# A change to a kernel

A Trainium2 kernel in Tile. Each change is traced through the code before it is run; then its result is given, and at the end why.

## The inputs

From the reference program:

~~~python
D_MODEL = 1024
BATCH = 1
SEQ = 256
DEPTH = 2
PLE_DIM = 256
DIFF_HEADS = 8
DIFF_HEAD_DIM = 64
DIFF_V_DIM = 2 * DIFF_HEAD_DIM
MLA_HEADS = 8
MLA_Q_RANK = 384
MLA_KV_RANK = 256
MLA_NOPE_DIM = 64
MLA_ROPE_DIM = 32
MLA_V_DIM = 64
ROPE_THETA = 10000.0
REL_BUCKETS = 32
REL_MAX_DIST = 128
DENSE_FF = 2816
N_EXPERTS = 8
TOP_K = 2
EXPERT_FF = 3584
EXPERT_BLOCK = 128
Q_BLOCK = 128
EPS = 1e-5
DEEPNORM_ALPHA = (2.0 * DEPTH) ** 0.25
DEEPNORM_BETA = (8.0 * DEPTH) ** -0.25
N_DENSE = (DEPTH + 1) // 2
N_MOE = DEPTH // 2
DIFF_Q_COLS = DIFF_HEADS * 2 * DIFF_HEAD_DIM
DIFF_K_COLS = DIFF_HEADS * 2 * DIFF_HEAD_DIM
DIFF_V_COLS = DIFF_HEADS * DIFF_V_DIM
GATE_COLS = 2 * D_MODEL
IN_SIZES = (DIFF_Q_COLS, DIFF_K_COLS, DIFF_V_COLS, MLA_Q_RANK, MLA_KV_RANK, MLA_ROPE_DIM, GATE_COLS)
IN_SPLIT_IDX = [sum(IN_SIZES[:j + 1]) for j in range(len(IN_SIZES) - 1)]
IN_COLS = sum(IN_SIZES)
kernel_name = "hybrid_diffattn_mla_gated_moe_deepnorm"
~~~

The reference program's inputs, by name, type and shape:

~~~text
x: float32 [1, 256, 1024]
p: float32 [2, 1, 256, 256]
positions: int32 [1, 256]
rel_bias_table: float32 [32, 8]
w_in: float32 [2, 1024, 5792]
b_gate: float32 [2, 2048]
lambda_q1: float32 [2, 64]
lambda_k1: float32 [2, 64]
lambda_q2: float32 [2, 64]
lambda_k2: float32 [2, 64]
diff_subln_g: float32 [2, 128]
mla_q_norm_g: float32 [2, 384]
w_uq: float32 [2, 384, 768]
mla_kv_norm_g: float32 [2, 256]
w_ukv: float32 [2, 256, 1024]
w_branch_diff: float32 [2, 1024, 1024]
w_branch_mla: float32 [2, 512, 1024]
w_out: float32 [2, 1024, 1024]
ln_mix_g: float32 [2, 1024]
ln_mix_b: float32 [2, 1024]
dense_w1: float32 [1, 1024, 2816]
dense_w3: float32 [1, 1024, 2816]
dense_w2: float32 [1, 2816, 1024]
router_w: float32 [1, 1024, 8]
expert_w1: float32 [1, 8, 1024, 3584]
expert_w3: float32 [1, 8, 1024, 3584]
expert_w2: float32 [1, 8, 3584, 1024]
w_ple_gate: float32 [2, 1024, 1024]
w_ple_proj: float32 [2, 256, 1024]
ln_ffn_g: float32 [2, 1024]
ln_ffn_b: float32 [2, 1024]
~~~

## The kernel

This version passes the check below. Parts that the changes do not touch are left out, as marked.

~~~python
import contextlib
import math
import numpy as np
import concourse.bass as bass
import concourse.tile as tile
from concourse import mybir
from concourse.masks import make_identity
F32 = mybir.dt.float32
F32R = mybir.dt.float32r
BF16 = mybir.dt.bfloat16
I32 = mybir.dt.int32
U32 = mybir.dt.uint32
# ... lines 13 to 15 left out
PSUM = bass.MemoryType.PSUM
D = 1024
T = 256
DEPTH = 2
KC = D // 128
H = 8
FF = 2816
NE = 8
EF = 3584
EPS = 1e-5
ALPHA = (2.0 * DEPTH) ** 0.25
NEG = -1e30
MLA_SCALE = 96.0 ** -0.5
MAGIC = 12582912.0
RSQRT_MAGIC = float(0x5F3759DF - (1 << 22) - (1 << 30))
C_DQ, C_DK, C_DV, C_CQ, C_G = 0, 1024, 2048, 3072, 3744
BLK = (slice(0, 128), slice(128, 384))
MM_BUFS = 4
RAW_BUFS = 4
# ... lines 35 to 44 stand in the diff
        m, e = math.frexp(x)
        p = math.ldexp(round(math.ldexp(m, bits)), e - bits)
        out.append(p)
        x -= p
    return out
def shape_consts():
    inv = np.power(10000.0, -(np.arange(16, dtype=np.float64) / 16.0)).astype(np.float32)
    b = np.arange(32)
    big = 2.0 ** 30
    n = np.arange(0, 4096)
    large = 16 + (np.log(np.maximum(n, 1).astype(np.float32) / np.float32(16))
                  / np.float32(math.log(8.0)) * np.float32(16)).astype(np.int32)
    bucket = np.where(n < 16, n, np.minimum(large, 31))
    lo = np.array([np.min(n[bucket == i]) for i in b], np.float64)
    hi = np.array([np.max(n[bucket == i]) for i in b], np.float64)
    lo[0], hi[31] = -big, big
    c = np.zeros((128, 18), np.float32)
    c[:, 0] = np.tile(lo, 4)
    c[:, 1] = np.tile(hi, 4)
    c[:, 2:18] = inv[None, :]
    return c
class Net:
    def __init__(self, tc, ins, consts, out, tap=None):
        self.tc, self.nc, self.i, self.c, self.out = tc, tc.nc, ins, consts, out
        self.rsum = {}
        self.hold, self.first = [], []
        self.ready = []
        self.xp, self.turn, self.width = None, 0, 1024
        self.mh = 3
        self.tap = tap or (lambda name, ap: None)
    def fetch(self, src, a, b):
        if self.xp is not None and self.turn % (RAW_BUFS + XRAW_BUFS) < XRAW_BUFS:
            raw = self.xp.tile([128, 2048], F32, name="raw", tag="xraw", bufs=XRAW_BUFS)
        else:
            raw = self.wp.tile([128, 2048], F32, name="raw", tag="raw", bufs=RAW_BUFS)
        self.turn += 1
        self.nc.sync.dma_start(raw[:, :a * b].rearrange("p (a b) -> p a b", a=a), src)
        return raw
    def parts(self, raw, a, b, lo=None):
        nc = self.nc
        hi = self.wp.tile([128, 2048], F32R, name="whi", tag="whi", bufs=HI_BUFS)
        lo = self.wp.tile([128, 2048], F32R, name="wlo", tag="wlo", bufs=LO_BUFS) if lo is None else lo
        step = max(1, self.width // b) * b
        for c0 in range(0, a * b, step):
            s = slice(c0, min(c0 + step, a * b))
            self.latest = nc.scalar.copy(hi[:, s], raw[:, s])
            with self.after(self.hold.pop() if self.hold else None):
                nc.vector.tensor_tensor(lo[:, s], raw[:, s], hi[:, s], op=OP.subtract)
        return [[t[:, k * b:(k + 1) * b] for k in range(a)] for t in (hi, lo)]
    def stream(self, src, a, b):
        return self.parts(self.fetch(src, a, b), a, b)
    @staticmethod
    def rows(w, k0, nk, c0, ncol):
        return w[k0 * 128:(k0 + nk) * 128, c0:c0 + ncol].rearrange("(k p) n -> p k n", p=128)
    def mm3(self, ps, sh, sl, mh, ml, first, last):
        mm = self.nc.tensor.matmul
        mm(ps, sh, ml, start=first, stop=False)
        mm(ps, sh, mh, start=False, stop=False)
        mm(ps, sl, mh, start=False, stop=last)
    def after(self, i):
        return self.tc.issue_after(i.ins) if i else contextlib.nullcontext()
    def split(self, hi, lo, src):
        self.nc.scalar.copy(hi, src)
        self.nc.vector.tensor_tensor(lo, src, hi, op=OP.subtract)
    def rsqrt(self, y, s, n, d):
# ... lines 110 to 114 left out
        for _ in range(3):
# ... lines 116 to 121 left out
    def start(self):
        nc, cp, i = self.nc, self.cp, self.i
        self.x = cp.tile([128, 2, D], F32, name="x")
        nc.sync.dma_start(self.x[:, 0], i["x"][0, 0:128, :])
        self.ident = cp.tile([128, 128], F32, name="ident")
        make_identity(nc, self.ident)
# ... lines 128 to 135 left out
        self.rw = cp.tile([128, KC, NE], F32, name="rw")
        for r0, nr, nm in ((0, 6, "mla_q_norm_g"), (6, 4, "mla_kv_norm_g"), (10, 2, "diff_subln_g")):
            nc.sync.dma_start(vec[r0:r0 + nr], i[nm].rearrange("l (a p) -> (l a) p", p=128))
    def vectors(self):
        nc, cp, i = self.nc, self.cp, self.i
        pv = self.ap.tile([128, 512], F32, name="pv", tag="at")
        nc.tensor.transpose(pv[:, :12], self.vec, self.ident[:12, :12])
# ... lines 143 to 146 left out
        for c0 in (0, 256):
            nc.gpsimd.affine_select(out=self.mask[:, c0:c0 + 128], in_=self.mask[:, c0:c0 + 128],
                                    pattern=[[-1, 128]], compare_op=OP.is_ge, fill=NEG, base=0,
                                    channel_multiplier=1)
    def lambdas(self):
        nc, cp, i = self.nc, self.cp, self.i
        lam = self.mp.tile([128, 2, 2, 2, 64], F32, name="lam", tag="ed", bufs=2)
        for a, nm in enumerate(("lambda_q1", "lambda_q2", "lambda_k1", "lambda_k2")):
            src = i[nm]
# ... lines 156 to 170 left out
    def rope_tables(self):
        nc, cp, i = self.nc, self.cp, self.i
        with self.tc.tile_pool(name="rope", reuse_waits="tile", bufs=1) as rp:
            cst = self.cst
            pi = rp.tile([128, 2], I32, name="pi")
            nc.sync.dma_start(pi, i["positions"].rearrange("o (t p) -> p (o t)", p=128))
            pf = rp.tile([128, 2], F32, name="pf")
            nc.vector.tensor_copy(pf, pi)
            ang = rp.tile([128, 2, 16], F32, name="ang")
            for tb in range(2):
                nc.vector.tensor_scalar(ang[:, tb], cst[:, 2:18], pf[:, tb:tb + 1], None, op0=OP.mult)
            kk, n0, n1 = (rp.tile([128, 2, 16], F32, name=nm) for nm in ("kk", "n0", "n1"))
# ... lines 183 to 197 left out
            nearest(kk, ang, 1.0 / tau)
            add(ang, kk, -pt[0])
            for n in (1, 2):
                add(ang, n0, p0[n])
                add(ang, n1, p1[n])
                add(ang, kk, -pt[n])
            nearest(kk, ang, 1.0 / tau)
            for n in range(3):
                add(ang, kk, -pt[n])
# ... lines 207 to 209 left out
            nc.vector.scalar_tensor_tensor(kk, ang, -1.0, ang, op0=OP.mult, op1=OP.min)
            nc.vector.tensor_scalar(kk, kk, math.pi / 2.0, None, op0=OP.add)
            nc.scalar.activation(self.cs[:, 0], kk, AF.Sin)
        self.tap("cs", self.cs)
    def bias_start(self):
# ... lines 215 to 222 left out
        parts = self.bparts = []
        for n in range(3):
# ... lines 225 to 229 left out
            parts.append(q)
        ptot = 256 + 64 + 32 + 1
        ih_, fh_ = (bp.tile([128, 768], F32, name=nm, tag="ed", bufs=2) for nm in ("bpi", "bpf"))
# ... lines 233 to 249 left out
    def bias_unit(self, u):
        nc, bp, fl = self.nc, self.mp, self.bpos
        lo, hi = self.cst[:, 0:1], self.cst[:, 1:2]
        qb, ng, k0, g0 = (0, 32, 320, 8 * u) if u < 4 else (1, 64, 256, 8 * (u - 4))
# ... lines 254 to 258 left out
        nc.vector.tensor_scalar(mx, d, lo, hi, op0=OP.max, op1=OP.min)
        nc.vector.tensor_tensor(oh, d, mx, op=OP.is_equal)
        ps = self.ap.tile([128, 512], F32, name="bps", tag="at")
# ... lines 262 to 267 left out
        if u in (3, 11):
            for c0 in ((0,) if u == 3 else (256,)):
                nc.gpsimd.affine_select(out=self.bias[:, :, c0:c0 + 128], in_=self.bias[:, :, c0:c0 + 128],
                                        pattern=[[0, H], [-1, 128]], compare_op=OP.is_ge, fill=NEG, base=0,
                                        channel_multiplier=1)
    def transpose_x(self, tb, cs=(0, 1)):
        nc = self.nc
        for k0 in (4 * c for c in cs):
            ps = self.ap.tile([128, 4, 128], F32, name="xps", tag="at")
            for k in range(4):
                nc.tensor.transpose(ps[:, k, :], self.x[:, tb, (k0 + k) * 128:(k0 + k + 1) * 128], self.ident)
            self.split(self.xh[:, k0:k0 + 4, tb * 128:(tb + 1) * 128],
                       self.xl[:, k0:k0 + 4, tb * 128:(tb + 1) * 128], ps)
    def new_xt(self):
        self.x2 = self.tp.tile([128, KC, 2, T], F32R, name="x2", tag="x2")
        self.xh, self.xl = self.x2[:, :, 0], self.x2[:, :, 1]
    def load_gb(self, nm, l, pool, **kw):
        t = pool.tile([128, 2, D], F32, name="gb", **kw)
        return self.fill_gb(nm, l, t)
    def fill_gb(self, nm, l, t):
        for n, k in enumerate("gb"):
            s = self.i[f"{nm}_{k}"]
            self.nc.gpsimd.dma_start(t[:, n], bass.AP(tensor=s.tensor, offset=s.offset + l * D, ap=[[0, 128], [1, D]]))
        return t[:, 0], t[:, 1]
    def finish_load(self):
        self.last = self.load_gb("ln_ffn", 1, self.mp, tag="g", bufs=2)
    def finish(self):
        g, b = self.last
        self.fu = self.mp.tile([128, 2, D], F32, name="fu", tag="g", bufs=2)
        for tb in range(2):
            self.ln_start(tb, g, self.fu)
        self.ln_root(0, 2)
        for tb in range(2):
# ... lines 301 to 308 left out
        self.nc.vector.scalar_tensor_tensor(xv, xv, f, ps, op0=OP.mult, op1=OP.add,
                                            accum_out=self.rsum[tb][:, c:c + 1])
    def layernorm(self, tb, g, b, u, after):
        self.ln_start(tb, g, u)
        with self.after(self.first[1] if self.first else None):
            self.ln_root(tb)
        for c in range(2):
# ... lines 316 to 318 left out
            after(tb, c)
    def ln_start(self, tb, g, u, tag="mh"):
# ... lines 321 to 323 left out
        nm = sp.tile([128, 1], F32, name="lnm", bufs=2)
# ... lines 325 to 327 left out
        w = self.mp.tile([128, D], BF16, name="lnw", tag=tag, bufs=self.mh if tag == "mh" else 2)
        nc.vector.tensor_scalar(nm, s[:, 0:1], s[:, 1:2], -1.0 / D, op0=OP.add, op1=OP.mult)
        with self.after(self.first[0] if tb and self.first else None):
            nc.scalar.activation(w, r, AF.Square, bias=nm, accum_out=self.lv[:, tb:tb + 1])
        nc.vector.scalar_tensor_tensor(u[:, tb], r, nm, g, op0=OP.add, op1=OP.mult)
    def ln_root(self, tb, n=1):
        self.rsqrt(self.ly[:, tb:tb + n], self.lv[:, tb:tb + n], n, D)
    def ln_scale(self, tb, b, u, c, out=None):
# ... lines 336 to 339 left out
    def xs(self, ps, hv, lv, k0, nk, tb, ntot, lhs):
        s = slice(tb * 128, (tb + 1) * 128)
        for k in range(nk):
            kk = k0 + k
# ... lines 344 to 348 left out
    def wide(self, ps, hv, lv, a, nk, x2):
        mm = self.nc.tensor.matmul
        cs = slice(a * 128, (a + 1) * 128)
        both = ps.rearrange("p a b -> p (a b)")
        for k in range(nk):
            end = k == nk - 1
            hi = (both, hv[k][:, cs], x2[:, k].rearrange("p a b -> p (a b)"))
            lo = (ps[:, 0], lv[k][:, cs], x2[:, k, 0])
            for m, one in enumerate((lo, hi) if end else (hi, lo)):
                mm(*one, start=k == 0 and m == 0, stop=end and m == 1)
    def mixer(self, l):
        nc, i = self.nc, self.i
        w_in = i["w_in"][l]
        mp, sp = self.mp, self.sp
        xt = (self.xh, self.xl)
        first = l == 0
# ... lines 365 to 367 left out
        for c0, n in ((C_CQ, 384), (C_CQ + 384, 288)):
# ... lines 369 to 376 left out
        for j, (c0, n) in enumerate(((0, 384), (384, 288))):
# ... lines 378 to 380 left out
        for tb in range(2):
# ... lines 382 to 386 left out
        for tb in range(2):
# ... lines 388 to 402 left out
        def dqk(n):
            dst, c0, g = ((dq, C_DQ), (dk, C_DK))[n // 4] + (n % 4,)
# ... lines 405 to 440 left out
        for tb in range(2):
# ... lines 442 to 469 left out
        st = self.mla_scores(0, qt, kt)
        for h in range(H):
            e = st
            if h + 1 < H:
                st = self.mla_scores(h + 1, qt, kt)
# ... lines 475 to 483 left out
        def gates(n):
            g, k0 = n // 2, 4 * (n % 2)
            gs = slice(g * 512, (g + 1) * 512)
# ... lines 487 to 502 left out
        st = self.diff_scores(l, 0, dq, dk)
        for h in range(H):
            e, rc = st
            if h + 1 < H:
                st = self.diff_scores(l, h + 1, dq, dk)
# ... lines 508 to 527 left out
        for g in (2, 3, 0, 1):
            gs = slice(g * 512, (g + 1) * 512)
# ... lines 530 to 537 left out
        def branch(c, g, nm, lhs, ks):
            pss = [self.mmp.tile([128, 512], F32, name=nm, tag="mm") for _ in range(2)]
            gs = slice(g * D + c * 512, g * D + (c + 1) * 512)
# ... lines 541 to 570 left out
        raw = self.fetch(self.rows(i["w_out"][l], 4, 4, 512, 512), 4, 512)
        w.append(self.parts(raw, 4, 512, mp.tile([128, 2048], F32R, name="wl", tag="kt")))
# ... lines 573 to 577 left out
        with self.tc.manual_schedule():
            for tb in range(2):
                for c in range(2):
                    self.xs(acc[tb][c], *w[c], 4, 4, tb, KC, (mh, ml))
            if first:
                raw = self.fetch(*self.gate_tile(l, 1))
# ... lines 584 to 595 left out
            if first:
# ... lines 597 to 601 left out
            if first:
                self.gate1 = self.parts(raw, 4, 512)
# ... lines 604 to 623 left out
    def mla_scores(self, h, qt, kt):
        nc, sp = self.nc, self.sp
        s = self.ap.tile([128, 512], F32, name="sm", tag="at")
# ... lines 627 to 631 left out
        for b, r in enumerate(BLK):
# ... lines 633 to 635 left out
        for b, r in enumerate(BLK):
            nc.scalar.activation(e[:, r], e[:, r], AF.Exp, bias=mx[:, b:b + 1], scale=MLA_SCALE, accum_out=sm[:, b:b + 1])
        nc.vector.reciprocal(sm, sm)
        for b, r in enumerate(BLK):
            nc.vector.tensor_scalar(e[:, r], e[:, r], sm[:, b:b + 1], None, op0=OP.mult)
        return e
    def mla_out(self, h, st, vm, oh, ol):
        nc = self.nc
        o = self.ap.tile([128, 2, 128], F32, name="ovp", tag="at")
        v = vm[:, :, h - h % 2:h - h % 2 + 2, :].rearrange("p t a b -> p t (a b)")
        nc.tensor.matmul(o[:, 0, :], v[:, 0], st[:, 0, :], start=True, stop=True)
        nc.tensor.matmul(o[:, 1, :], v[:, 0], st[:, 1, :], start=True, stop=False)
        nc.tensor.matmul(o[:, 1, :], v[:, 1], st[:, 2, :], start=False, stop=True)
        p = slice(64 * (h % 2), 64 * (h % 2) + 64)
        self.split(oh[p, h // 2], ol[p, h // 2], o[p].rearrange("p a b -> p (a b)"))
    def diff_scores(self, l, h, dq, dk):
        nc, mp, sp = self.nc, self.mp, self.sp
# ... lines 653 to 656 left out
        for m in range(2):
            s = self.ap.tile([128, 512], F32, name="sd", tag="at")
# ... lines 659 to 662 left out
            for b, r in enumerate(BLK):
# ... lines 664 to 666 left out
            for b, r in enumerate(BLK):
# ... lines 668 to 672 left out
        for b, r in enumerate(BLK):
            nc.vector.scalar_tensor_tensor(e[:, 0, r], e[:, 1, r], cc[:, b:b + 1], e[:, 0, r], op0=OP.mult, op1=OP.add)
        return e, rc
    def diff_out(self, h, st, rc, v, oa, oss):
        o = self.av(st, v[:, :, h, :], 128, [(oa[:, b, h, :], rc[:, 0, b:b + 1]) for b in range(2)])
        for b in range(2):
            self.nc.scalar.activation(o[:, 2 + b, :], oa[:, b, h, :], AF.Square, accum_out=oss[:, h, b:b + 1])
    def probs_t(self, e):
        nc = self.nc
        pt = self.ap.tile([128, 4, 128], F32, name="ptp", tag="at")
        for j in range(3):
            nc.tensor.transpose(pt[:, j, :], e[:, j * 128:(j + 1) * 128], self.ident)
        st = self.mp.tile([128, 3, 128], F32, name="pts", tag="pts", bufs=2)
        nc.scalar.copy(st, pt[:, 0:3, :])
        return st
    def av(self, st, v, n, dst):
        nc = self.nc
        o = self.ap.tile([128, 4, 128], F32, name="avp", tag="at")
        nc.tensor.matmul(o[:, 0, :n], st[:, 0, :], v[:, 0, :], start=True, stop=True)
        nc.tensor.matmul(o[:, 1, :n], st[:, 1, :], v[:, 0, :], start=True, stop=False)
        nc.tensor.matmul(o[:, 1, :n], st[:, 2, :], v[:, 1, :], start=False, stop=True)
# ... lines 694 to 696 left out
    def ple_load(self, l):
        nc, mp = self.nc, self.mp
        pt = mp.tile([128, 2, 256], F32, name="pt", tag="vm")
        nc.gpsimd.dma_start(pt, self.i["p"][l, 0].rearrange("(t p) c -> p t c", p=128))
        w = self.fetch(self.rows(self.i["w_ple_proj"][l], 0, 2, 0, D), 2, D).rearrange("p (a b) -> p a b", a=2)
        wph, wpl = (mp.tile([128, 2, D], F32R, name=nm, tag=tag) for nm, tag in (("wph", "t1"), ("wpl", "t2")))
        for k in range(2):
            self.split(wph[:, k], wpl[:, k], w[:, k])
        pth, ptl = (mp.tile([128, 2, T], F32R, name=nm, tag="ed", bufs=2) for nm in ("pth", "ptl"))
        ps = self.ap.tile([128, 2, T], F32, name="ptps", tag="at")
        for k in range(2):
            for tb in range(2):
                nc.tensor.transpose(ps[:, k, tb * 128:(tb + 1) * 128], pt[:, tb, k * 128:(k + 1) * 128], self.ident)
        self.split(pth, ptl, ps)
        self.ple = (wph, wpl), (pth, ptl)
    def ple_product(self, tb):
        w, p = self.ple
        for g in range(2):
            ps = self.prs[tb, g] = self.mmp.tile([128, 512], F32, name="prps", tag="mm")
            gs = slice(g * 512, (g + 1) * 512)
            self.xs(ps, [w[0][:, k, gs] for k in range(2)], [w[1][:, k, gs] for k in range(2)], 0, 2, tb, 2, p)
# ... lines 718 to 722 left out
    def gate_add(self, pr, pss, g):
        nc = self.nc
        for tb in range(2):
            gs = slice(g * 512, (g + 1) * 512)
            sg = self.mp.tile([128, 512], F32, name="plsg", tag="mh", bufs=3)
            nc.scalar.activation(sg, pss[tb], AF.Sigmoid)
            nc.vector.tensor_tensor(pr[:, tb, gs], pr[:, tb, gs], sg, op=OP.mult)
            nc.vector.scalar_tensor_tensor(self.x[:, tb, gs], self.x[:, tb, gs], ALPHA, pr[:, tb, gs],
                                           op0=OP.mult, op1=OP.add)
    def gate_ps(self):
        return [self.mmp.tile([128, 512], F32, name="plps", tag="mm") for _ in range(2)]
    def gate_mm(self, pss, w, n, tbs=(0, 1)):
        for tb in tbs:
            self.xs(pss[tb], *w, 4 * (n % 2), 4, tb, KC, (self.xh, self.xl))
    def ple_gate(self, l):
        pr = self.mp.tile([128, 2, D], F32, name="pr")
# ... lines 739 to 753 left out
    def dense(self, j):
        nc, i, mp = self.nc, self.i, self.mp
        w1, w3, w2 = (i[k][j] for k in ("dense_w1", "dense_w3", "dense_w2"))
        blocks = [(c0, min(512, FF - c0)) for c0 in range(0, FF, 512)]
        acc = [[self.ap.tile([128, 512], F32, name="dacc", tag="at") for _ in range(2)] for _ in range(2)]
        def up(w, c0, n):
            pss = [self.mmp.tile([128, 512], F32, name="hps", tag="mm")[:, :n] for _ in range(2)]
            nk = 2048 // n
            for k0 in range(0, KC, nk):
                hv, lv = self.stream(self.rows(w, k0, nk, c0, n), nk, n)
                for tb in range(2):
                    self.xs(pss[tb], hv, lv, k0, nk, tb, KC, (self.xh, self.xl))
            return pss
        def turned(hs, n):
            hh, hl = (mp.tile([128, 4, T], F32R, name=nm, bufs=2) for nm in ("hh", "hl"))
            nq = n // 128
            for tb in range(2):
                ps = self.mmp.tile([128, 4, 128], F32, name="dtp", tag="mm")
                for q in range(nq):
                    nc.tensor.transpose(ps[:, q, :], hs[tb][:, q * 128:(q + 1) * 128], self.ident)
                ts = slice(tb * 128, (tb + 1) * 128)
                self.split(hh[:, :nq, ts], hl[:, :nq, ts], ps[:, :nq])
            return hh, hl
        def down(c0, n, hh, hl, between=None):
            r0 = c0 // 128
            w = [self.stream(self.rows(w2, r0 + q, 2, 0, D), 2, D) for q in range(0, n // 128, 2)]
            for tb in range(2):
                s = slice(tb * 128, (tb + 1) * 128)
                for q in range(n // 128):
                    for c in range(2):
                        cs = slice(c * 512, (c + 1) * 512)
                        hv, lv = w[q // 2]
                        self.mm3(acc[tb][c], hh[:, q, s], hl[:, q, s], hv[q % 2][:, cs], lv[q % 2][:, cs],
                                 r0 + q == 0, r0 + q == FF // 128 - 1)
                if c0 + n == FF:
                    for c in range(2):
                        self.residual(tb, c, acc[tb][c], 1.0)
                elif tb == 0 and between:
                    between()
        prev, last = None, []
        for c0, n in blocks:
            pa = up(w1, c0, n)
            hs = []
            for tb in range(2):
                h = mp.tile([128, 512], F32, name="hf", bufs=4)
                nc.scalar.activation(h[:, :n], pa[tb], AF.Silu)
                hs.append(h)
            t = turned(prev[2], prev[1]) if prev else None
            pb = up(w3, c0, n)
            for tb in range(2):
                nc.vector.tensor_tensor(hs[tb][:, :n], hs[tb][:, :n], pb[tb], op=OP.mult)
            if prev:
                down(prev[0], prev[1], *t, (lambda: last.extend(turned(hs, n))) if c0 + n == FF else None)
            prev = (c0, n, hs)
        down(prev[0], prev[1], *last)
    def norm_and_transpose(self, nm, l):
        u = self.mp.tile([128, 2, D], F32, name="lnu")
        g, b = self.load_gb(nm, l, self.mp, tag="gb")
        self.new_xt()
        for tb in range(2):
            self.layernorm(tb, g, b, u, lambda tb, c: self.transpose_x(tb, (c,)))
        self.first = []
    def route_tables(self):
        nc, rp = self.nc, self.rp
        self.io = rp.tile([128, 128], F32, name="io")
        nc.gpsimd.iota(self.io, pattern=[[1, 128]], base=0, channel_multiplier=0, allow_small_or_imprecise_dtypes=True)
        self.place = rp.tile([128, NP, 2], F32, name="place")
        nc.gpsimd.iota(self.place, pattern=[[1, NP], [NP, 2]], base=0, channel_multiplier=0,
# ... lines 822 to 826 left out
        self.fold = rp.tile([128, 64], F32, name="fold")
        nc.gpsimd.tensor_tensor(self.fold, self.ident[:, 0:64], self.ident[:, 64:128], op=OP.add)
    def before_moe(self, l, xp):
        nc, mp, rp, j = self.nc, self.mp, self.rp, l // 2
        self.hold, self.first = [], []
        self.route_tables()
        raws = [self.fetch(*self.gate_tile(l, n)) for n in range(4)]
        self.xp, self.turn = xp, 0
        his, los = ([self.side(nm, F32R, n, own, extra) for n in range(4)]
                    for nm, own, extra in (("whi", HI_BUFS, XHI_BUFS), ("wlo", LO_BUFS, XLO_BUFS)))
        gws = [[[t[n][:, k * 512:(k + 1) * 512] for k in range(4)] for t in (his, los)] for n in range(4)]
        def high(n):
            nc.scalar.copy(his[n], raws[n])
        def low(n):
            nc.vector.tensor_tensor(los[n], raws[n], his[n], op=OP.subtract)
        rwh, rwl = (mp.tile([128, KC, NE], F32R, name=nm) for nm in ("rwh", "rwl"))
# ... lines 843 to 850 left out
        rps = self.ap.tile([128, 512], F32, name="rps", tag="at")
        for k in range(KC):
            self.mm3(rps[:NE, :T], rwh[:, k], rwl[:, k], self.xh[:, k, :], self.xl[:, k, :], k == 0, k == KC - 1)
        low(1)
        pr = mp.tile([128, 2, D], F32, name="pr")
        self.ple_out(pr, 0)
        pss = [self.gate_ps()]
        self.gate_mm(pss[0], gws[0], 0, (0,))
        m, gg, eq = self.choose(rps)
        self.gate_mm(pss[0], gws[0], 0, (1,))
        self.ple_out(pr, 1)
        nc.scalar.activation(gg[:, :, 1:2], gg[:, :, 1:2], AF.Exp)
        cps = self.counts()
        self.rank(cps)
        high(2)
        high(3)
        self.begin(j)
        self.gate_mm(pss[0], gws[1], 1)
        low(2)
# ... lines 870 to 876 stand in the diff
        self.xtl = rp.tile([128, 2, D], F32R, name="xtl", tag="xtl")
        for tb in range(2):
            self.split(self.xth[:, tb], self.xtl[:, tb], self.x[:, tb])
        self.gate_mm(pss[1], gws[3], 3)
        self.gate_add(pr, pss[0], 0)
        for s in range(2):
            self.cast_hi(s)
            self.cast_lo(s)
        self.gate_add(pr, pss[1], 1)
    def choose(self, rps):
        nc, mp = self.nc, self.mp
        lt = mp.tile([NE, T], F32, name="lt")
        nc.vector.tensor_copy(lt, rps[:NE, :T])
        ps = self.ap.tile([128, 2, 256], F32, name="rtp", tag="at")
        for tb in range(2):
            nc.tensor.transpose(ps[:, tb, :NE], lt[:, tb * 128:(tb + 1) * 128], self.ident[:NE, :NE])
# ... lines 893 to 897 left out
        for tb in range(2):
            nc.vector.max(v8[:, tb], lg[:, tb])
        for tb in range(2):
# ... lines 901 to 905 left out
        nc.vector.tensor_tensor(eq, f8[:, :, 0:2, None].to_broadcast([128, 2, 2, NE]),
                                self.io[:, None, None, :NE].to_broadcast([128, 2, 2, NE]), op=OP.is_equal)
# ... lines 908 to 912 left out
    def counts(self):
        nc, ut, mb = self.nc, self.ut, self.mb
        ps = self.ap.tile([128, 512], F32, name="rkp", tag="at")
# ... lines 916 to 921 left out
    def permute(self, a, b):
# ... lines 923 to 925 left out
        nc.vector.tensor_reduce(self.info[:, a:b], pd[:, a:b], op=OP.add, axis=AX.X)
    def rank(self, ps):
        nc, mp, rp = self.nc, self.mp, self.rp
        st = self.rst = mp.tile([128, 6, NE], F32, name="rst")
        self.pd = mp.tile([128, 6, NE, NE], F32, name="pd")
        self.info = rp.tile([128, 6, NE], F32, name="info")
        self.meta = rp.tile([128, 2 * NE + 1], I32, name="meta")
        key = mp.tile([128, NE], F32, name="key")
        nc.vector.tensor_copy(st[:, 4], self.io[:, :NE])
        nc.vector.scalar_tensor_tensor(key, ps[:, 16:24], float(NE), st[:, 4], op0=OP.mult, op1=OP.subtract)
        nc.vector.tensor_copy(st[:, 5], ps[:, 16:24])
# ... lines 937 to 945 left out
        nc.vector.tensor_copy(self.meta[:, :2 * NE], self.info[:, 4:6].rearrange("p a b -> p (a b)"))
    def places(self, ps, m, gg, eq):
        nc, mp, st = self.nc, self.mp, self.rst
        sl = st[:, 0:2]
# ... lines 950 to 953 left out
        nc.vector.tensor_tensor(gg[:, :, 1:2], gg[:, :, 1:2], gg[:, :, 0:1], op=OP.mult)
        for tb in range(2):
            nc.vector.tensor_scalar(st[:, 2 + tb], eq[:, tb, 0], gg[:, tb, 0:1], None, op0=OP.mult)
            nc.vector.scalar_tensor_tensor(st[:, 2 + tb], eq[:, tb, 1], gg[:, tb, 1:2], st[:, 2 + tb],
                                           op0=OP.mult, op1=OP.add)
        self.permute(0, 4)
        over = mp.tile([128, 2], F32, name="over")
        nc.vector.tensor_scalar(over[:, 0:1], self.info[:, 5, 0:1], -float(LCAP), 0.0, op0=OP.add, op1=OP.max)
        nc.vector.tensor_scalar(over[:, 1:2], self.info[:, 5, 1:2], -float(SCAP), None, op0=OP.add)
        nc.vector.tensor_tensor(over[:, 0:1], over[:, 0:1], over[:, 1:2], op=OP.max)
        nc.vector.tensor_copy(self.meta[:, 2 * NE:], over[:, 0:1])
# ... lines 965 to 982 stand in the diff
                nc.scalar.copy(g[:, k, 1].rearrange("p (a b) -> p a b", a=2), ps[:, :, LCAP:c])
    def two(self, ps, st, mh, ml, first, last):
        mm = self.nc.tensor.matmul
# ... lines 986 to 1000 stand in the diff
        self.jobs = [(q, s, s) for q, s in ORDER] if jobs is None else jobs
        self.blocks, self.steps = self.plan(self.jobs)
        self.raws, self.expert, self.his, self.los = [], {}, [], []
        for _ in range(ahead):
            self.more()
    def more(self):
# ... lines 1007 to 1024 stand in the diff
        return self.wp.tile([128, 2048], dt, name=name, tag=name, bufs=own)
    def halves(self, s):
        n = 2 if s >= len(self.steps) - 2 else 1
# ... lines 1028 to 1127 stand in the diff
                st = turn[bi]["st"]
                order = [(c, k) for k in range(2) for c in range(2)]
# ... lines 1130 to 1136 stand in the diff
                        self.mm3(accs[m]["acc"][c], st[0][:, r // 4, r % 4], st[1][:, r // 4, r % 4], *w, *ends)
            for f in end[s]:
                f()
    def hidden(self):
        return self.mp.tile([128, 512], F32, name="mh", bufs=self.mh)
    def lift(self, ups, hid, bi, mat):
        out = []
        for ps in ups.pop((bi, mat)):
            h = self.hidden()
            self.nc.scalar.copy(h, ps)
            out.append(h)
        hid.setdefault(bi, []).append(out)
    def gated(self, ups, hid, bi):
        hid[bi] = []
        for ps in ups.pop((bi, 0)):
            h = self.hidden()
            self.nc.scalar.activation(h, ps, AF.Silu)
            hid[bi].append(h)
    def product(self, ups, hid, bi):
        for h, ps in zip(hid[bi], ups.pop((bi, 1))):
            self.nc.vector.tensor_tensor(h, h, ps, op=OP.mult)
    def turn_pe(self, hid, turn, bi):
        nc = self.nc
        small = self.jobs[self.blocks[bi][0]][2]
        hs = hid.pop(bi)
# ... lines 1162 to 1173 stand in the diff
    def turn_silu(self, turn, bi):
        turn[bi]["s"] = []
        for ps in turn[bi]["ps"]:
            s = self.mp.tile([128, 4, SCAP], F32, name="fs", bufs=2)
            self.nc.scalar.activation(s, ps[:, 0], AF.Silu)
            turn[bi]["s"].append(s)
    def turn_mult(self, turn, bi):
# ... lines 1181 to 1187 stand in the diff
    def turn_large(self, turn, bi):
        hh, hl = (self.mp.tile([128, 2, 4, 128], F32R, name=nm, tag=nm, bufs=2) for nm in ("hi", "lo"))
        for n, ps in enumerate(turn[bi]["ps"]):
            self.split(hh[:, n], hl[:, n], ps)
# ... lines 1192 to 1205 stand in the diff
    def combine(self, accs, m, parts, done):
        nc = self.nc
        q, role, _ = self.jobs[m]
        st, (yh, yl) = accs[m]["st"], accs[m]["y"]
# ... lines 1210 to 1216 stand in the diff
            gate = self.info[:, 2 + tb, 2 * q + role:2 * q + role + 1]
            nc.vector.scalar_tensor_tensor(self.x[:, tb, cs], ps, gate, self.x[:, tb, cs],
                                           op0=OP.mult, op1=OP.add, **kw)
        if done:
            done()
    def moe(self):
        nc, tc, j = self.nc, self.tc, self.j
        with tc.manual_schedule():
            self.run(self.finish)
        over = nc.values_load(self.meta[0:1, 2 * NE:], min_val=0, max_val=T)
        with tc.If(over > 0):
            for r in (0, 1, 2, NP, NP + 1, NP + 2):
                q, role = r % NP, r // NP
                cap = SCAP if role else LCAP
# ... lines 1231 to 1237 stand in the diff
                    self.run(None, False)
                    for tb in range(2):
                        for c in range(2):
                            nc.vector.tensor_reduce(self.rsum[tb][:, c:c + 1], self.x[:, tb, c * 512:(c + 1) * 512],
                                                    op=OP.add, axis=AX.X)
            self.finish_load()
            self.finish()
def body(tc, ins, consts, out, tap=None):
    n = Net(tc, ins, consts, out, tap)
    def pool(name, **kw):
        return tc.tile_pool(name=name, bufs=1, reuse_waits="tile", **kw)
    with pool("const") as cp, pool("small") as sp, pool("weights") as wp, \
            tc.tile_pool(name="mm", bufs=MM_BUFS, space=PSUM) as mmp, tc.tile_pool(name="at", bufs=8 - MM_BUFS, space=PSUM) as ap:
        n.cp, n.sp, n.wp, n.mmp, n.ap = cp, sp, wp, mmp, ap
        with pool("bias") as n.bp, pool("xt") as n.tp:
# ... lines 1253 to 1264 left out
        with pool("route") as n.rp:
            with pool("xraw") as xp:
# ... lines 1267 to 1269 left out
                n.mh = MH_BUFS
# ... lines 1271 to 1274 left out
_INS = ["x", "p", "positions", "rel_bias_table", "w_in", "b_gate", "lambda_q1", "lambda_k1", "lambda_q2", "lambda_k2",
        "diff_subln_g", "mla_q_norm_g", "w_uq", "mla_kv_norm_g", "w_ukv", "w_branch_diff", "w_branch_mla", "w_out",
        "ln_mix_g", "ln_mix_b", "dense_w1", "dense_w3", "dense_w2", "router_w", "expert_w1", "expert_w3", "expert_w2",
        "w_ple_gate", "w_ple_proj", "ln_ffn_g", "ln_ffn_b"]
def kernel(**inputs):
# ... lines 1280 to 1283 left out
    def external(name, a):
        a = np.ascontiguousarray(a)
        arrays[f"in_{name}_dram"] = a
        return nc.dram_tensor(f"in_{name}_dram", a.shape, mybir.dt.from_np(a.dtype), kind="ExternalInput").ap()
# ... lines 1288 to 1290 left out
    out = nc.dram_tensor("out_0_dram", (1, T, D), F32, kind="ExternalOutput").ap()
# ... lines 1292 to 1295 left out
~~~

## The check

Each version is built for the chip and then run in the instruction-level simulator with its race detector on. The run must end, and the outputs must be finite and agree with the reference within bounds. A version can fail by a data race, a semaphore race, a deadlock, NaN or inf, wrong values, a read of memory that it has not written, or a refusal by the build. The simulator fills memory that was never written with NaN and refuses most reads of bytes that still belong to an earlier tile. Tile gives a tile its slot at its first write; tiles of one tag take their slots in the order in which the code first writes them, while other ready work may be reordered; a deadlock over slots is found when the kernel is built. The race detector takes semaphore waits and drains, with what follows from them, as order. Queue order serves between TensorE's matmuls and transposes, except in the row-tile case below; on another engine it does not order a compute instruction's write after an earlier compute instruction's read, whatever the distance. It also counts as data races, when nothing orders them, two engines on one PSUM bank and 32-partition quadrant, reads included; two matmuls from different row tiles of one tiling mode into one bank and quadrant; and two Pool instructions in which different Q7 cores both read or both write the same 16 partitions, the cores being counted from each operand's start partition. A wait on an engine's compute instruction covers its earlier compute instructions. Most reads of SBUF or PSUM bytes last written under another tensor's name are refused, padding included.

## Change 1, to the kernel above

~~~diff
--- before.py
+++ after.py
@@ -35,10 +35,11 @@
 XRAW_BUFS = 2
 HI_BUFS, XHI_BUFS = 3, 2
 LO_BUFS, XLO_BUFS = 2, 2
-MH_BUFS = 5
+MH_BUFS = 4
+BN = 1024
 LCAP, SCAP = 128, 64
 NP = NE // 2
-ORDER = ((0, 1), (0, 0), (1, 1), (1, 0), (2, 0), (2, 1), (3, 0), (3, 1))
+ORDER = tuple((q, s) for q in range(NP) for s in (0, 1))
 def _pieces(x, bits, n):
     out = []
     for _ in range(n):
@@ -870,7 +871,7 @@
         pss.append(self.gate_ps())
         self.gate_mm(pss[1], gws[2], 2)
         self.places(cps, m, gg, eq)
-        self.sel = rp.tile([128, 2, NP, 256], F32R, name="sel", tag="sel")
+        self.sel = rp.tile([128, 2, 2, 256], F32R, name="sel")
         self.select(0)
         low(3)
         self.xth = rp.tile([128, 2, D], F32R, name="xth")
@@ -965,18 +966,18 @@
     def select(self, q):
         nc = self.nc
         for tb in range(2):
-            nc.vector.tensor_scalar(self.sel[:, tb, q, :LCAP], self.io, self.info[:, tb, 2 * q:2 * q + 1], None,
+            nc.vector.tensor_scalar(self.sel[:, tb, q % 2, :LCAP], self.io, self.info[:, tb, 2 * q:2 * q + 1], None,
                                     op0=OP.is_equal)
-            nc.vector.tensor_scalar(self.sel[:, tb, q, LCAP:].rearrange("p (a b) -> p a b", a=2),
+            nc.vector.tensor_scalar(self.sel[:, tb, q % 2, LCAP:].rearrange("p (a b) -> p a b", a=2),
                                     self.io[:, None, :SCAP].to_broadcast([128, 2, SCAP]),
                                     self.info[:, tb, 2 * q + 1:2 * q + 2], None, op0=OP.is_equal)
-    def gather(self, g, q, ks, c=LCAP + SCAP):
+    def gather(self, g, q, ks, c, pool, tag):
         nc = self.nc
         for k in ks:
-            ps = self.ap.tile([128, 2, 256], F32, name="gps", tag="at")
+            ps = pool.tile([128, 2, 256], F32, name="gps", tag=tag)
             for a, xt in enumerate((self.xth, self.xtl)):
                 for tb in range(2):
-                    nc.tensor.matmul(ps[:, a, :c], xt[:, tb, k * 128:(k + 1) * 128], self.sel[:, tb, q, :c],
+                    nc.tensor.matmul(ps[:, a, :c], xt[:, tb, k * 128:(k + 1) * 128], self.sel[:, tb, q % 2, :c],
                                      start=tb == 0, stop=tb == 1)
             nc.scalar.copy(g[:, k, 0:3:2], ps[:, :, :LCAP])
             if c > LCAP:
@@ -986,15 +987,16 @@
         mm(ps, st, ml, start=first, stop=False)
         mm(ps, st, mh, start=False, stop=last)
     def plan(self, jobs):
-        blocks = [(m, c0, min(1024, EF - c0)) for m in range(len(jobs)) for c0 in range(0, EF, 1024)]
-        steps, prev = [], None
-        for bi, (m, c0, n) in enumerate(blocks):
-            nk = 2048 // n
+        lanes, cuts = min(2, len(jobs)), range(0, EF, BN)
+        blocks = [(m + a, c0, min(BN, EF - c0)) for m in range(0, len(jobs), lanes) for c0 in cuts for a in range(lanes)]
+        steps = []
+        for b0 in range(0, len(blocks) + lanes, lanes):
             for mat in (0, 1):
-                steps += [("up", bi, mat, k0, nk) for k0 in range(0, KC, nk)]
-            if bi:
-                steps += [("down", bi - 1, 0, q, 2) for q in range(0, blocks[bi - 1][2] // 128, 2)]
-        steps += [("down", len(blocks) - 1, 0, q, 2) for q in range(0, blocks[-1][2] // 128, 2)]
+                for b in range(b0, min(b0 + lanes, len(blocks))):
+                    steps += [("up", b, mat, k0) for k0 in range(0, KC, 2048 // blocks[b][2])]
+            late = list(range(max(0, b0 - lanes), b0))
+            for b in late if b0 >= len(blocks) else late[::-1]:
+                steps += [("down", b, 0, r) for r in range(0, blocks[b][2] // 128, 2)]
         return blocks, steps
     def begin(self, j, jobs=None, ahead=RAW_BUFS + XRAW_BUFS):
         self.j = j
@@ -1007,18 +1009,18 @@
         t = len(self.raws)
         if t >= len(self.steps):
             return
-        kind, bi, mat, k0, nk = self.steps[t]
+        kind, bi, mat, k0 = self.steps[t]
         m, c0, n = self.blocks[bi]
         if m not in self.expert:
             q, role, _ = self.jobs[m]
             self.expert[m] = self.nc.values_load(self.meta[0:1, 2 * q + role:2 * q + role + 1],
                                                  engines=[mybir.EngineType.SP], min_val=0, max_val=NE - 1)
         if kind == "up":
-            nm, r, c0 = ("expert_w1", "expert_w3")[mat], k0, c0
+            nm, r, nk = ("expert_w1", "expert_w3")[mat], k0, 2048 // n
         else:
-            nm, r, c0, n = "expert_w2", c0 // 128 + k0, 0, D
+            nm, r, nk, c0, n = "expert_w2", c0 // 128 + k0, 2, 0, D
         w = self.i[nm][self.j][bass.ds(self.expert[m], 1), r * 128:(r + nk) * 128, c0:c0 + n]
-        self.raws.append((self.fetch(w.rearrange("o (k p) n -> p (o k) n", p=128), nk, n), nk, n))
+        self.raws.append(self.fetch(w.rearrange("o (k p) n -> p (o k) n", p=128), nk, n))
     def side(self, name, dt, turn, own, extra):
         if turn % (own + extra) < extra:
             return self.xp.tile([128, 2048], dt, name=name, tag="x" + name, bufs=extra)
@@ -1028,100 +1030,111 @@
         return [slice(k * 2048 // n, (k + 1) * 2048 // n) for k in range(n)]
     def cast_hi(self, s):
         if s < len(self.steps):
-            raw, a, b = self.raws[s]
+            raw = self.raws[s]
             hi = self.side("whi", F32R, s, HI_BUFS, XHI_BUFS)
             for p in self.halves(s):
                 self.nc.scalar.copy(hi[:, p], raw[:, p])
             self.his.append(hi)
     def cast_lo(self, s):
         if s < len(self.steps):
-            raw, a, b = self.raws[s]
+            raw = self.raws[s]
             lo = self.side("wlo", F32R, s, LO_BUFS, XLO_BUFS)
             for p in self.halves(s):
                 self.nc.vector.tensor_tensor(lo[:, p], raw[:, p], self.his[s][:, p], op=OP.subtract)
             self.los.append(lo)
     def run(self, done=None, pairs=True):
-        nc, mp, steps, blocks = self.nc, self.mp, self.steps, self.blocks
-        mid, end = ({s: [] for s in range(len(steps) + 8)} for _ in range(2))
+        nc, mp, steps, blocks, jobs = self.nc, self.mp, self.steps, self.blocks, self.jobs
+        total = len(steps)
+        mid, end = ({s: [] for s in range(total + 16)} for _ in range(2))
         first, last = {}, {}
-        for s, (kind, bi, mat, k0, nk) in enumerate(steps):
+        for s, (kind, bi, mat, k0) in enumerate(steps):
             first.setdefault((kind, bi, mat), s)
             last[kind, bi, mat] = s
         gs, ups, hid, accs, turn = {}, {}, {}, {}, {}
+        wide = LCAP + SCAP if pairs else LCAP
         def new_g(q):
             gs[q] = mp.tile([128, KC, 3, 128], F32R, name="g", bufs=2)
-        order = list(dict.fromkeys(q for q, _, _ in self.jobs))
-        wide = LCAP + SCAP if pairs else LCAP
+        lanes = 2 if pairs else 1
+        order = list(dict.fromkeys(q for q, _, _ in jobs))
         new_g(order[0])
-        self.gather(gs[order[0]], order[0], range(KC), wide)
+        self.gather(gs[order[0]], order[0], range(KC), wide, self.ap, "at")
         if done:
-            mid[len(steps) - 16].append(self.finish_load)
-        for a, q in enumerate(order[1:]):
-            m = [x for x, job in enumerate(self.jobs) if job[0] == q][0] - 1
-            bi = [x for x, blk in enumerate(blocks) if blk[0] == m][2]
-            s0 = first["up", bi, 0]
-            mid[s0 - 6].append(lambda q=q: self.select(q))
-            mid[s0].append(lambda q=q: new_g(q))
-            for x in range(4):
-                end[s0 + x].append(lambda q=q, x=x: self.gather(gs[q], q, (2 * x, 2 * x + 1), wide))
+            mid[total - 16].append(self.finish_load)
+        def after(b0):
+            return last["up", b0 + lanes - 1, 1] + 1
+        for q in order[1:]:
+            m = [x for x, job in enumerate(jobs) if job[0] == q][0]
+            b0 = [x for x, blk in enumerate(blocks) if blk[0] == m - 2][2]
+            mid[first["up", b0, 0]].append(lambda q=q: self.select(q))
+            mid[after(b0)].append(lambda q=q: new_g(q))
+            for x, d in enumerate((0, 1, 2, 4, 5, 6, 7, 7)):
+                end[after(b0) + d].append(lambda q=q, x=x: self.gather(gs[q], q, (x,), wide, self.mmp, "mm"))
         for bi, (m, c0, n) in enumerate(blocks):
-            small, nb = self.jobs[m][2], n // 512
+            small = jobs[m][2]
             s1, s3 = last["up", bi, 0], last["up", bi, 1]
-            d0 = first["down", bi, 0]
             if small:
                 for mat, s in ((0, s1), (1, s3)):
                     mid[s + 1].append(lambda bi=bi, mat=mat: self.lift(ups, hid, bi, mat))
+                t = last["down", bi - lanes, 0] if bi >= lanes else s3 + 2
             else:
                 mid[s1 + 1].append(lambda bi=bi: self.gated(ups, hid, bi))
                 mid[s3 + 1].append(lambda bi=bi: self.product(ups, hid, bi))
-            if bi + 1 < len(blocks):
-                t = last["up", bi + 1, 0]
-                short = blocks[bi + 1][2] == 512
-            else:
-                t, short = first["down", bi - 1, 0], True
+                t = s3 + n // 512 + (1 if n > 512 else 0)
             end[t].append(lambda bi=bi: self.turn_pe(hid, turn, bi))
             if small:
                 mid[t + 1].append(lambda bi=bi: self.turn_silu(turn, bi))
-                mid[t + (1 if short else 2)].append(lambda bi=bi: self.turn_mult(turn, bi))
-                mid[t + (2 if short else 3)].append(lambda bi=bi: self.turn_small(turn, bi))
+                mid[t + 1].append(lambda bi=bi: self.turn_mult(turn, bi))
+                mid[t + 2].append(lambda bi=bi: self.turn_small(turn, bi))
             else:
                 mid[t + 1].append(lambda bi=bi: self.turn_large(turn, bi))
             if c0 + n == EF:
-                d1 = last["down", bi, 0]
-                over = m == len(self.jobs) - 1
-                mid[max(d1 - 3, d0)].append(lambda m=m: self.sel_t(accs, m))
-                x, y, z = (d1, d1, d1) if over else (d1 + 1, d1 + 1, d1 + 2)
-                (end if over else mid)[x].append(lambda m=m: self.acc_split(accs, m))
-                for part in range(1 if over else 4):
-                    end[y if over else y + part].append(
-                        lambda m=m, part=part, over=over: self.combine(accs, m, range(4) if over else (part,), done if over else None))
+                d0, d1 = first["down", bi, 0], last["down", bi, 0]
+                def parts(*at):
+                    for part, s in enumerate(at):
+                        end[s].append(lambda m=m, part=part: self.combine(accs, m, (part,), None))
+                if m == len(jobs) - 1:
+                    end[d0].append(lambda m=m: self.sel_t(accs, m))
+                    end[d1].append(lambda m=m: self.acc_split(accs, m))
+                    end[d1].append(lambda m=m: self.combine(accs, m, range(4), done))
+                elif m == len(jobs) - 2:
+                    end[d0].append(lambda m=m: self.sel_t(accs, m))
+                    mid[d1 + 1].append(lambda m=m: self.acc_split(accs, m))
+                    parts(*[d1 + 1] * 4)
+                elif small:
+                    end[d0].append(lambda m=m: self.sel_t(accs, m))
+                    mid[d1 + 1].append(lambda m=m: self.acc_split(accs, m))
+                    parts(*[d1 + 2] * 4)
+                else:
+                    z = after(bi + 4)
+                    end[z].append(lambda m=m: self.sel_t(accs, m))
+                    mid[z + 1].append(lambda m=m: self.acc_split(accs, m))
+                    parts(z + 2, z + 4, z + 5, z + 6)
         ah, al = HI_BUFS + XHI_BUFS - 1, LO_BUFS + XLO_BUFS - 1
-        for s in range(len(self.his), ah):
-            self.cast_hi(s)
-            if s < al:
+        for s in range(max(ah, al)):
+            if len(self.his) <= s < ah:
+                self.cast_hi(s)
+            if len(self.los) <= s < al:
                 self.cast_lo(s)
-        for s, (kind, bi, mat, k0, nk) in enumerate(steps):
+        for s, (kind, bi, mat, k0) in enumerate(steps):
             for f in mid[s]:
                 f()
             self.cast_hi(s + ah)
             self.cast_lo(s + al)
             self.more()
             m, c0, n = blocks[bi]
-            q, role, small = self.jobs[m]
+            q, role, small = jobs[m]
             hi, lo = self.his[s], self.los[s]
             if kind == "up":
                 if k0 == 0:
                     ups[bi, mat] = [self.mmp.tile([128, 512], F32, name="mps", tag="mm") for _ in range(n // 512)]
-                g = gs[q]
-                for k in range(nk):
-                    kk = k0 + k
+                for k in range(2048 // n):
                     for c in range(n // 512):
                         w = [t[:, k * n + c * 512:k * n + (c + 1) * 512] for t in (hi, lo)]
-                        ends = kk == 0, kk == KC - 1
+                        ends = k0 + k == 0, k0 + k == KC - 1
                         if small:
-                            self.two(ups[bi, mat][c], g[:, kk, 1], *w, *ends)
+                            self.two(ups[bi, mat][c], gs[q][:, k0 + k, 1], *w, *ends)
                         else:
-                            self.mm3(ups[bi, mat][c], g[:, kk, 0], g[:, kk, 2], *w, *ends)
+                            self.mm3(ups[bi, mat][c], gs[q][:, k0 + k, 0], gs[q][:, k0 + k, 2], *w, *ends)
             else:
                 if c0 == 0 and k0 == 0:
                     accs[m] = {"acc": [self.ap.tile([128, 512], F32, name="macc", tag="at") for _ in range(2)]}
@@ -1130,7 +1143,7 @@
                 for c, k in (order if len(self.halves(s)) == 2 else sorted(order)):
                     r = k0 + k
                     w = [t[:, k * D + c * 512:k * D + (c + 1) * 512] for t in (hi, lo)]
-                    ends = c0 + r == 0, c0 // 128 + r == EF // 128 - 1
+                    ends = c0 + r == 0, c0 + r * 128 == EF - 128
                     if small:
                         self.two(accs[m]["acc"][c], st[0][:, r // 4, r % 4], *w, *ends)
                     else:
@@ -1162,12 +1175,12 @@
         turn[bi] = {"ps": []}
         for n in range(self.blocks[bi][2] // 512):
             if small:
-                ps = self.ap.tile([128, 2, 4, SCAP], F32, name="ftp", tag="at")
+                ps = self.mmp.tile([128, 2, 4, SCAP], F32, name="ftp", tag="mm")
                 for a in range(2):
                     for q in range(4):
                         nc.tensor.matmul(ps[:, a, q, :], hs[a][n][:, q * 128:(q + 1) * 128], self.fold, start=True, stop=True)
             else:
-                ps = self.ap.tile([128, 4, 128], F32, name="htp", tag="at")
+                ps = self.mmp.tile([128, 4, 128], F32, name="htp", tag="mm")
                 for q in range(4):
                     nc.tensor.transpose(ps[:, q, :], hs[n][:, q * 128:(q + 1) * 128], self.ident)
             turn[bi]["ps"].append(ps)
@@ -1181,7 +1194,7 @@
         for s, ps in zip(turn[bi]["s"], turn[bi]["ps"]):
             self.nc.vector.tensor_tensor(s, s, ps[:, 1], op=OP.mult)
     def turn_small(self, turn, bi):
-        hh = self.mp.tile([128, 2, 4, 128], F32R, name="hi", tag="hi", bufs=2)
+        hh = self.mp.tile([128, 2, 4, 128], F32R, name="sh")
         for n, s in enumerate(turn[bi]["s"]):
             self.split(hh[:, n, :, :SCAP], hh[:, n, :, SCAP:], s)
         turn[bi] = {"st": (hh,)}
@@ -1192,14 +1205,14 @@
         turn[bi] = {"st": (hh, hl)}
     def sel_t(self, accs, m):
         q, _, small = self.jobs[m]
-        st = accs[m]["st"] = self.mp.tile([128, T], F32R, name="selt", bufs=2)
-        ps = self.ap.tile([128, 512], F32, name="stp", tag="at")
+        st = accs[m]["st"] = self.mp.tile([128, T], F32R, name="selt")
+        ps = self.mmp.tile([128, 512], F32, name="stp", tag="mm")
         c0 = LCAP * small
         for tb in range(2):
-            self.nc.tensor.transpose(ps[:, tb * 128:(tb + 1) * 128], self.sel[:, tb, q, c0:c0 + 128].bitcast(F32), self.ident)
+            self.nc.tensor.transpose(ps[:, tb * 128:(tb + 1) * 128], self.sel[:, tb, q % 2, c0:c0 + 128].bitcast(F32), self.ident)
         self.nc.scalar.copy(st, ps[:, :T])
     def acc_split(self, accs, m):
-        yh, yl = (self.mp.tile([128, D], F32R, name=nm, tag=nm, bufs=2) for nm in ("hi", "lo"))
+        yh, yl = (self.mp.tile([128, D], F32R, name=nm) for nm in ("yh", "yl"))
         for c in range(2):
             self.split(yh[:, c * 512:(c + 1) * 512], yl[:, c * 512:(c + 1) * 512], accs[m]["acc"][c])
         accs[m]["y"] = yh, yl
@@ -1210,7 +1223,7 @@
         for part in parts:
             tb, c = part // 2, part % 2
             cs = slice(c * 512, (c + 1) * 512)
-            ps = self.ap.tile([128, 512], F32, name="cbp", tag="at")
+            ps = self.mmp.tile([128, 512], F32, name="cbp", tag="mm")
             nc.tensor.matmul(ps, st[:, tb * 128:(tb + 1) * 128], yh[:, cs], start=True, stop=False)
             nc.tensor.matmul(ps, st[:, tb * 128:(tb + 1) * 128], yl[:, cs], start=False, stop=True)
             kw = {"accum_out": self.rsum[tb][:, c:c + 1]} if done else {}
@@ -1231,7 +1244,7 @@
                 n = nc.values_load(self.meta[0:1, NE + 2 * q + role:NE + 2 * q + role + 1], min_val=0, max_val=T)
                 with tc.If(n > cap):
                     for tb in range(2):
-                        nc.vector.tensor_scalar(self.sel[:, tb, q, :LCAP], self.io, float(cap),
+                        nc.vector.tensor_scalar(self.sel[:, tb, q % 2, :LCAP], self.io, float(cap),
                                                 self.info[:, tb, 2 * q + role:2 * q + role + 1],
                                                 op0=OP.add, op1=OP.is_equal)
                     self.begin(j, [(q, role, 0)])
~~~

### Trace

**1. Hunks in order.**
- Constants: `MH_BUFS` 5→4, `BN = 1024`, `ORDER` becomes (0,0),(0,1),(1,0)…(3,1).
- `sel` shrinks from four q slots to two. `select`, `gather`, `sel_t` and the overflow write index `q % 2`.
- `gather` takes a pool and tag: `at` for the first pair, `mm` for the later ones.
- `plan` interleaves two jobs, and steps become 4-tuples. `more`, the casts and `run` follow.
- `run` has new times for turns, gathers, `sel_t`, `acc_split` and `combine`.
- `ftp`, `htp`, `stp` and `cbp` move from `at` to `mm`.
- `sh` is a new tile with one buffer. `selt` drops to one buffer. `yh` and `yl` are new with one buffer each instead of sharing `hi`/`lo`.

**2. Plan.** Eight jobs and four cuts (1024, 1024, 1024, 512) give 32 blocks, even ones large and odd ones small. A full group at step S is: up b/w1 S..S+3, up b+1/w1 S+4..7, up b/w3 S+8..11, up b+1/w3 S+12..15. Then come downs of b-1 at S+16..19 and of b-2 at S+20..23. Group 0 has only its 16 ups. Group 6 (512 columns) has 8 ups, then downs 5 at S+8..11 and 4 at S+12..15. Group 8 has 16 ups, then downs 7 at S+16,17 and 6 at S+18,19. The last group (b0=32) has downs 30, then 31, at T..T+3, with total = T+4.

**3. `mm`, four slots: does any first write find four live tiles whose readers come later in code?** Within a step the order is mid, casts, matmuls, end.
- Full group: `gated` at mid S+4 frees (b,0) before (b+1,0) is written. `lift` at mid S+8 and `product` at mid S+12 do likewise.
- (b+1,1) holds two from S+12, and `turn_pe` of the large block at end S+14 takes two: four live. `turn_large` at mid S+15 and `lift` at mid S+16 free them all.
- Small `turn_pe` is at end S+19, freed by `turn_mult` at mid S+20.
- Group 0: block 1 has t = 15+2 = 17. Block 2's two `mps` plus two `ftp` make four, and mid 18 frees two.

Four is never exceeded here.

**4. Extra `mm` users.** Gathers for q=1 run in group 4 at end S+16,17,18,20,21,22,23,23. Each tile is copied out at once, and S+19 is left to the small turn. Combines for m=1 are at end S8+19, after block 9's `ftp` were read at mid S8+18. For m=0, z = S10+16, with combines at end S10+18,20,21,22. All take one tile at a time, so the pool holds.

**5. `at`, four slots.** m=1 and m=0 take two each in group 2. m=1 is split at mid d1+1 = S8+18. m=3 takes two at S10+16, with m=0 still live: four. m=0 is split at mid z+1 = S10+17, before m=2 is allocated at S10+20. The same pattern repeats up to m=7 at S26+16 and m=6 at S26+20, with m=4 split at S26+17. The first gather's tiles are copied out before any `macc`. No cycle.

**6. `sel` with two slots: does q=2 overwrite q=0 too early?** `select(2)` is at the first step of group 12. `sel_t` of m=1 is in group 8 and of m=0 at end S10+16, both earlier. `select(3)` is in group 20, while m=3 and m=2 use their `sel_t` in groups 16 and 18. Slot 1 is first written by `select(1)` in group 4, ahead of its gather. Every read is of written columns: `:192` in `gather`, and both duplicated halves in `sel_t`.

**7. `mh`, four buffers.** `gated` two (mid S+4), `lift` two (S+8): four. The large `turn_pe` at end S+14 frees two, and the second `lift` at mid S+16 takes them. `turn_pe` at end S+19 frees four, before the next group's `gated`. In group 0 the small turn at end 17 precedes mid 20. This closes exactly at four.

**8. `sh`, `hi`/`lo`, `g`.** `sh` of block b+1 is written at mid S+21 and read in the next group's S'+16..19. The next write is mid S'+21. After group 6 it is written at S6+13, read at S8+16,17 and rewritten at S8+19. `hi`/`lo` hold the block being read and the next one: two. `g` for q=2 takes q=0's slot, last read in group 6. `finish_load` at total-16 = S30+4 takes q=2's slot, and `fu` takes q=3's after its last up.

**9. Single `selt`, `yh`, `yl`: at the end, end[T+2] holds both the combines of m=6 and `sel_t` of m=7. Which comes first?** Block 30 is visited before 31, so `parts(*[d1 + 1] * 4)` is appended first and the old `selt` is read before its rewrite. `acc_split` of m=7 is at end T+3, after those combines.

**10. Values.** The stop flag `c0 + r * 128 == EF - 128` holds at 3072+384 = 3456. Block 31's `st` is ready at S30+13 and block 30's at S30+7, before T = S30+16. The last job is m=7. Its combine covers all four parts with `accum_out`, after m=6's, so row sums come from the final x. `meta` is filled in `rank` before `begin`, which now loads expert 1 as well (t=4).

**11. Casts and raws.** `ah` = 4 and `al` = 3. Two of each are made beforehand, so the prologue adds hi 2,3 and lo 2. At step s, hi s+4 reuses the slot of s-1. Raw s+6 reuses raw s, already split.

**12. Overflow branch.** One job gives lanes 1, four blocks and 42 steps. Turns are at t = 10, 18, 30, 36 and downs at 16, 28, 36, 40. `mm` peaks at four at step 10, freed at mid 11. `late` contains one block, so its order is trivial. `sel_t` is at end 40, split and combine at 41. The `q % 2` write, the gather and `sel_t` agree.

**13. Space.** `mh` −2048, `sel` −4096, `selt` −1024, `sh` +4096, `yh`/`yl` +8192: net +5120 bytes per partition. Weights and extras are 15 × 8192 = 122880. `g` 24576, `hi`/`lo` 16384, `mh` 8192, `sh` 4096, `selt` 1024, `yh`/`yl` 8192 and `fs` 2048 make 64512. `sel`, `xth`, `xtl` add 20480 and `x` 8192: 216064, plus small tables. The same sum for the passing kernel is 210944, plus those tables. The pool nesting and several tables are left out, so the total cannot be closed. The Trainium skill's SBUF page gives about 208 KiB usable (212992), so this is a real refusal risk. The passing kernel's unseen tables probably bring it to that figure or above, which leaves the builder's actual limit unknown.

**14. Operands.** The moved PSUM tiles are each 2 KiB, one bank. GpSimd gets no PSUM operand. Matmul and transpose shapes are unchanged.

**15. Weighing.** No ordering, slot or value fault was found. The riskiest new access is the single `selt` rewritten at end[T+2], closed by the append order of `parts(...)` before block 31's `sel_t`. The open item is the 5120-byte growth. The forecast is a pass, with a build refusal for space as the main alternative.

Verdict before the run: it passes the check (chance of passing: 69 in 100).

### Result

The version passed the check. It also gave the right result on a Trainium2 chip.

## Why change 1 passed

A near version deadlocked:

~~~text
DeadlockException: Deadlock detected!
Tile hi_7596 (needed by I-7598, InstTensorCopy from kernel.py::108) is waiting for a slot of tag 'hi' (without tag= or offset=, a tile's tag is its name) of pool 'experts' (bufs=1); all of that tag's slots are held by hi_7273.
Tile ftp_7658 (needed by I-7659, InstMatmult from kernel.py::1181) is waiting for a slot of tag 'mm' of pool 'mm' (bufs=4); all of that tag's slots are held by htp_7586, htp_7591, mps_7548, mps_7549.
[cut]
~~~

From that version to this one (the hunks that bear on the fault; 4 others are left out):

~~~diff
--- before.py
+++ after.py
@@ -1075,5 +1076,5 @@
                 for mat, s in ((0, s1), (1, s3)):
                     mid[s + 1].append(lambda bi=bi, mat=mat: self.lift(ups, hid, bi, mat))
-                t = s3 + 2
+                t = last["down", bi - lanes, 0] if bi >= lanes else s3 + 2
             else:
                 mid[s1 + 1].append(lambda bi=bi: self.gated(ups, hid, bi))
@@ -1200,5 +1200,5 @@
         turn[bi] = {"st": (hh,)}
     def turn_large(self, turn, bi):
-        hh, hl = (self.mp.tile([128, 2, 4, 128], F32R, name=nm) for nm in ("hi", "lo"))
+        hh, hl = (self.mp.tile([128, 2, 4, 128], F32R, name=nm, tag=nm, bufs=2) for nm in ("hi", "lo"))
         for n, ps in enumerate(turn[bi]["ps"]):
             self.split(hh[:, n], hl[:, n], ps)
~~~

The place at issue is the `hi`/`lo` pair of a large block. In a full group, `t = s3 + n // 512 + (1 if n > 512 else 0)` puts `turn_large` at mid S+15. The previous large block's pair is read only by downs from S+16 on, here S+20..23 because of `late[::-1]`. Two pairs are therefore live, and `tag=nm, bufs=2` in `turn_large` provides for both.

The near version had the same `t` but left `bufs` out, so the pool's 1 applied. Its message says `hi_7596` waits while `hi_7273` holds the only slot. The holder's last readers stand later in the manual schedule, on TensorE behind the matmul that waits for `ftp_7658`, so they never run. The two `htp` tiles cannot be split out either. The two `mps` tiles are likely the small block's second product, whose `lift` follows on ScalarE. With them, `mm` is full, and `ftp_7658`, then placed by `t = s3 + 2`, waits as a consequence.

The slot rule comes from the message and the stated check; the live count of two comes from the code. Before change 1, outside the overflow branch, one large block's downs ended before the next block's turn, so that schedule did not need two pairs at this point. A run of this version with only `bufs=2` removed: not run.

The trace in hindsight. The forecast was right. Step 8 decided it, with "`hi`/`lo` hold the block being read and the next one: two"; step 3 gives the turn at S+15.

Step 8 is false where it says `sh` is "read in the next group's S'+16..19": before the short group 6 the reads fall at S6+8..11 and the rewrite at S6+13. Its "written at mid S+21" also fails in group 0, where t = 17 puts the write at mid 19. The order still holds.

Step 13's sums recount to 5120, 216064 and 210944. Its doubt is settled: the build found room. The printed sum lies above the 212992 bytes of the Trainium skill's SBUF page, so that figure is not the limit of this build. Its "unseen tables probably" rested on left-out lines and a guess.

To carry over. When a Tile schedule interleaves two jobs, count for each tag the tiles written before the older one's last reader in code order, and compare with `bufs`. Do it for staging tiles whose own line the change leaves alone, as with `hi`/`lo` here.
